# A change to a kernel

A Trainium2 kernel in raw Bass. Each change is traced through the code before it is run; then its result is given, and at the end why.

## The inputs

From the reference program:

~~~python
D_MODEL = 2048
BATCH = 1
SEQ = 256
DEPTH = 1
D_RNN = 2048
RNN_BLOCKS = 16
RNN_BLOCK_W = D_RNN // RNN_BLOCKS
CONV_W = 4
LRU_C = 8.0
HEAD_DIM = 128
HEADS_PER_GROUP = 8
DILATED_GROUPS = ((128, 1), (512, 4), (2048, 16))
N_GROUPS = len(DILATED_GROUPS)
N_ATTN_HEADS = N_GROUPS * HEADS_PER_GROUP
D_QKV = N_ATTN_HEADS * HEAD_DIM
D_ATTN_OUT = HEADS_PER_GROUP * HEAD_DIM
ATTN_BLOCK = 128
ROPE_THETA = 500000.0
ROT_DIM = HEAD_DIM // 4
NORM_EPS = 1e-6
SPLIT_SIZES = (D_RNN, D_RNN, D_QKV, D_QKV, D_QKV, D_ATTN_OUT, D_MODEL, D_MODEL)
D_IN_TOTAL = 2 * D_RNN + 3 * D_QKV + D_ATTN_OUT + 2 * D_MODEL
DEPTH_2 = 2
CTX_LEN = 256
GRID_W = 64
D_MIX = D_MODEL
ATT_WIDTH = D_MIX // 2
POOL_WIDTH = D_MIX // 4
CONV_WIDTH = D_MIX - ATT_WIDTH - POOL_WIDTH
ATT_HEADS = 8
ATT_HD = ATT_WIDTH // (2 * ATT_HEADS)
ATT_VD = 2 * ATT_HD
POOL_WINDOWS = (2, 4, 8, 16)
POOL_GROUPS = len(POOL_WINDOWS)
POOL_GD = POOL_WIDTH // POOL_GROUPS
CONV_K = 31
Q_BLOCK = 128
EPS = 1e-6
def setup_inputs(seed=0):
    out = dict(first_inputs(seed))
    for name, value in second_inputs(seed + 1).items():
        if name != "x":
            out[name + "_2"] = value
    return out
def setup_inputs(seed=0):
    import zlib
    import numpy as np
    out = dict(_drawn_inputs(seed))
    spreads = {}
    factors = {'b_rg': 8.0,
     'b_ig': 8.0,
     'ln_post_g': 3.881,
     'b_mod_2': 4.352,
     'norm_g_2': 5.092,
     'lambda_q1_2': 6.335,
     'lambda_k1_2': 6.06,
     'lambda_q2_2': 7.448,
     'lambda_k2_2': 64.0,
     'subln_g_2': 23.649,
     'pool_scale_2': 8.0,
     'b_dw_2': 34.087,
     'conv_ln_g_2': 32.185,
     'conv_ln_b_2': 64.0}
    for name, (base, spread) in spreads.items():
        noise = np.random.default_rng([zlib.crc32(name.encode()), seed]).standard_normal(out[name].shape)
        drawn = base * np.exp(spread * noise) if base else spread * noise
        out[name] = jnp.asarray(drawn.astype(out[name].dtype))
    for name, factor in factors.items():
        out[name] = (out[name] * factor).astype(out[name].dtype)
    return out
~~~

## The kernel

This version passes the check below. Parts that the changes do not touch are left out, as marked.

~~~python
from collections import namedtuple
from contextlib import ExitStack
import math
import concourse.bass as bass
from concourse import mybir
F32 = mybir.dt.float32
F32R = mybir.dt.float32r
ALU = mybir.AluOpType
ACT = mybir.ActivationFunctionType
AX = mybir.AxisListType
ds = bass.ds
P = 128
T = 256
NT = T // P
D = 2048
KT = D // P
CH = 512
EPS = 1e-6
D_RNN = 2048
HG = 8
# ... lines 21 to 35 left out
NCH = D // CH
# ... lines 37 to 41 left out
HP = H2 // 2
# ... lines 43 to 50 left out
SCALE2 = float(D // 2 // (2 * H2)) ** -0.5
STRAIGHT = 4
# ... lines 53 to 136 left out
        first = AT[h][2 * x.values * t]
# ... lines 138 to 155 left out
class Chain:
    def __init__(self, sem):
        self.sem, self.base, self.n = sem, 0, 0
    def link(self, ins):
        ins.then_inc(self.sem, 1)
        self.n += 1
        return self.base + self.n
    def wait(self, eng, value=None):
        eng.wait_ge(self.sem, self.base + self.n if value is None else value)
    def enter(self, step, per):
        self.first = self.base + self.n
# ... lines 167 to 171 left out
def build_program(nc, t, out):
    with ExitStack() as ctx:
        KB = 1024
        base = nc.sbuf_base + (-nc.sbuf_base) % 64
        def at(name, off, shape, dt=F32):
            return nc.alloc_sbuf_tensor_at(name, shape, dt, offset=base + off)
# ... lines 178 to 199 left out
        o_hi = at("o_hi", regO, [P, HG, T], F32R)
        o_lo = at("o_lo", regO + 8 * KB, [P, HG, T], F32R)
# ... lines 202 to 252 left out
        sm = at("sm", cm + 4096, [P, 64])
# ... lines 254 to 276 left out
        vc = at("vc", regO + 8 * KB, [P, NT, H2 * P])
        H = KB // 2
# ... lines 279 to 288 left out
        qkT2 = at("qkT2", rt + 57 * H, [P, 2, CH])
        prb = at("prb", rt + 65 * H, [P, 4, CH])
        prb_r = turned_view("prb", rt + 65 * H, [P, 4, CH])
        aT = at("aT", rt + 81 * H, [P, 8, P])
        o2s = at("o2s", rt + 89 * H, [P, 2, NT, P])
        rtmp2 = at("rtmp2", rt + 93 * H, [P, NT, CH])
        kcs = at("kcs", rt + 101 * H, [P, 2, T])
# ... lines 296 to 334 left out
        X = [ctx.enter_context(nc.psum_tensor(f"aux{a}", [P, CH], F32)) for a in range(4)]
        LNPRE, CONVW, CONVB, BRG, BIG = 0, 16, 80, 96, 112
# ... lines 337 to 345 left out
        roped, qkT_ps, qkT_sb, scores_ps, masked, negmax, probs = (
            sem(n) for n in ("roped", "qkT_ps", "qkT_sb", "scores_ps", "masked", "negmax", "probs"))
        pT_ps, pT_sb, pv_ps, og_ready, oT_ps, oT_hi, oT_lo = (
# ... lines 349 to 361 left out
            def at(self, name, value):
                use = self.use - (name == "roped")
                return self.sems[name], self.totals[name] * use + value
# ... lines 365 to 376 left out
        WHOLE = dict(
# ... lines 378 to 381 left out
            aT_ps=H2, aT_sb=2 * H2, pv_ps=H2, o_sb=H2, sq=2 * H2, ms=HP, sd=HP, og=4 * HP, oT_ps=HP, o_hi=HP, o_lo=HP,
# ... lines 383 to 509 left out
        def _(sp):
# ... lines 511 to 513 left out
            def tokens(m):
# ... lines 515 to 658 left out
                def link(ins):
                    nonlocal n
                    ins.then_inc(S["win"], 1)
                    n += 1
                    pool.wait_ge(*S.at("win", n))
# ... lines 664 to 685 left out
                        pool.tensor_copy(kcs[:, :, :], kc[:, 2 * p:2 * p + 2, :]).then_inc(S["keys_r"], 4)
# ... lines 687 to 749 left out
        def _(pe):
            def turn(dst, src):
                return pe.transpose(dst.bitcast(F32R), src, ident[:, :])
# ... lines 753 to 771 left out
            def scores(p, g):
                for h in range(2):
                    pe.wait_ge(qkT_sb, 6 * p + 2 * g + h + 1)
                    x = X[h]
                    pe.matmul(x[:, 0:P], qkT[:, h, 0:P], qkT[:, h, 2 * P:3 * P], start=True, stop=True)
                    pe.matmul(x[:, P:3 * P], qkT[:, h, P:2 * P], qkT[:, h, 2 * P:4 * P],
                              start=True, stop=True).then_inc(scores_ps, 1)
# ... lines 779 to 789 left out
            def pv(p, h):
                pe.wait_ge(pT_sb, 2 * p + h + 1)
                if h == 0:
                    pe.wait_ge(masked, 6 * p + 6)
                else:
                    pe.wait_ge(og_ready, 2 * p + 1)
                hs = slice(h * P, (h + 1) * P)
                o = X[2][:, P:2 * P]
                for g in range(NG):
                    pe.matmul(o, pT[:, 3 * g], vt[:, g, 0, hs], start=g == 0, stop=g == NG - 1)
                o = X[2][:, 2 * P:3 * P]
                for g in range(NG):
                    pe.matmul(o, pT[:, 3 * g + 1], vt[:, g, 0, hs], start=g == 0, stop=False)
                    last = pe.matmul(o, pT[:, 3 * g + 2], vt[:, g, 1, hs], start=False, stop=g == NG - 1)
                last.then_inc(pv_ps, 1)
            def t_o(p):
                pe.wait_ge(og_ready, 2 * p + 2)
                pe.wait_ge(pT_sb, 2 * p + 2)
                for h in range(2):
                    for m in range(NT):
                        last = turn(X[2][:, (2 * h + m) * P:(2 * h + m + 1) * P], og_r[:, m, h, :])
                last.then_inc(oT_ps, 1)
# ... lines 812 to 973 left out
            def context_keys(s):
                S = ST[s]
                q = QA(s)
                for c in range(4):
                    if c >= 2:
                        pe.wait_ge(*S.at("ev_act", c - 1))
                        pe.wait_ge(*S.at("ev_dve", c - 1))
                    else:
                        pair_free(s, c)
                    for g in range(8):
# ... lines 984 to 987 left out
                        if c in (1, 2) and g == 4:
                            pe.wait_ge(*S.at("ev_act", c))
                            pe.wait_ge(*S.at("ev_dve", c))
# ... lines 991 to 993 left out
            def stream(s):
# ... lines 995 to 999 left out
                def t_qk(p, first):
                    if rotary:
                        pe.wait_ge(*S.at("roped", 8 * (p + 1)))
                    else:
                        pe.wait_ge(*S.at("ev_dve", STRAIGHT + 2 * p + 1))
                        pe.wait_ge(*S.at("ev_act", STRAIGHT + 2 * p + 1))
                    for h in range(2):
# ... lines 1007 to 1013 stand in the diff
                                last = turn(X[h][:, (2 * j + m) * P:(2 * j + m + 1) * P], qk2_r[:, m, (2 * j + h) * P:(2 * j + h + 1) * P])
                        last.then_inc(S["qkT_ps"], 1)
                def scores(p, h):
                    if h == 0:
                        pe.wait_ge(*S.at("qkT_sb", 4 * p + 4))
                        pe.wait_ge(*S.at("keys_r", 4 * p + 4))
                        pe.wait_ge(*S.at("o_sb", 2 * p))
                    else:
                        pe.wait_ge(*S.at("aT_sb", 4 * p + 2))
                        pe.wait_ge(*S.at("o_hi", p))
                        pe.wait_ge(*S.at("o_lo", p))
# ... lines 1025 to 1040 stand in the diff
                        pe.wait_ge(*S.at("o_sb", 2 * p))
                    for m in range(NT):
                        for k in range(nk):
                            last = turn(X[m + h][:, k * P:(k + 1) * P], prb_r[:, m, k * P:(k + 1) * P])
                    last.then_inc(S["aT_ps"], 1)
                def pv(p, h):
                    pe.wait_ge(*S.at("aT_sb", 4 * p + 2 * h + 2))
                    if h == 0:
                        pe.wait_ge(*S.at("prob", 8 * p + 8))
                    else:
                        pe.wait_ge(*S.at("o_sb", 2 * p + 1))
                    pe.wait_ge(*S.at("ev_act", STRAIGHT + 2 * p + 2))
                    pe.wait_ge(*S.at("ev_dve", STRAIGHT + 2 * p + 2))
                    for m in range(NT):
                        for k in range(nk):
                            own = s != 0 and k < 2
                            v = vg[:, k, h * P:(h + 1) * P] if own else vc[:, k % 2, ds(256 * p + P * h, P)]
                            last = pe.matmul(X[3][:, (2 * h + m) * P:(2 * h + m + 1) * P], aT[:, 4 * m + k], v,
                                             start=k == 0, stop=k == nk - 1)
                    last.then_inc(S["pv_ps"], 1)
                def t_o(p):
                    pe.wait_ge(*S.at("og", 4 * p + 4))
                    for h in range(2):
                        for m in range(NT):
                            last = turn(X[2][:, (2 * h + m) * P:(2 * h + m + 1) * P], og2_r[:, h, m])
                    last.then_inc(S["oT_ps"], 1)
                q = QA(s)
                for n in range(32):
                    mod_visit(q + n)
                    if n == 20:
                        pe.wait_ge(*S.at("ev_dve", 2))
                        eight(0, stg_r, 0).then_inc(S["uT_ps"], 1)
                    if n == 28:
                        pe.wait_ge(*S.at("ev_dve", 3))
                        pe.wait_ge(*S.at("ev_act", 3))
# ... lines 1076 to 1078 left out
                    if g == 0 and c >= 2:
                        pe.wait_ge(*S.at("ev_act", c - 1))
                        pe.wait_ge(*S.at("ev_dve", c - 1))
                    elif g == 0:
                        pair_free(s, c)
                    products(pe, q, n, (c + flip) % 2, 2 * g, a_hi, a_lo, g == 0, g == 7)
                def iteration(p, level):
                    q = QP(s, p)
                    for n in range(SGP):
                        mod_visit(q + n)
                        if level == 0:
                            if n == 8:
                                pe.wait_ge(*S.at("ev_dve", 4))
# ... lines 1092 to 1094 left out
                                pe.wait_ge(*S.at("pool_in", 32))
                                pe.wait_ge(*S.at("up_r", 2))
                                if s:
                                    pe.wait_ge(mod_chunk, len(SUMS) - (s == 1))
                                for g in range(4):
# ... lines 1100 to 1106 stand in the diff
                                pe.wait_ge(*S.at("prob", 8 * (p - 1) + 4))
                                t_o(p - 2)
                            if n == 7:
                                scores(p - 1, 1)
                            if n == 12:
                                t_probs(p - 1, 1)
# ... lines 1113 to 1122 stand in the diff
                            pe.wait_ge(*S.at("ev_dve", STRAIGHT + 2 * p + (c - 1)))
                        products(pe, q, n, (c + flip) % 2, 2 * g, a_hi, a_lo, g == 0, g == 7)
                iteration(0, 0)
                iteration(1, 1)
                for p in range(2, HP):
                    iteration(p, 2)
                q, p = QT(s), HP - 1
# ... lines 1130 to 1136 stand in the diff
                        pe.wait_ge(*S.at("ev_act", EV))
                        pe.wait_ge(*S.at("ev_dve", EV))
                        for m in range(NT):
# ... lines 1140 to 1162 stand in the diff
                            for k in range(4):
                                pe.matmul(X[m][:, :], c_hi[:, k, tokens], wpw_hi[region][:, k], start=k == 0, stop=False)
                                pe.matmul(X[m][:, :], c_lo[:, k, tokens], wpw_hi[region][:, k], start=False, stop=False)
                                last = pe.matmul(X[m][:, :], c_hi[:, k, tokens], wpw_lo[region][:, k], start=False, stop=k == 3)
                        last.then_inc(S["pw_ps"], 1)
                        t_o(p)
# ... lines 1169 to 1176 left out
                    if n < 8:
                        if n == 0:
                            pe.wait_ge(*S.at("ev_act", EV - 1))
                            pe.wait_ge(*S.at("ev_dve", EV - 1))
                        products(pe, q, n, flip, 2 * n, a_hi, a_lo, n == 0, n == 7)
                        continue
                    c, j = OUT_ORDER[n - 8]
                    if j == 0:
# ... lines 1185 to 1187 left out
                        elif c == 1:
                            pe.wait_ge(*S.at("ev_act", EV + 1))
                            pe.wait_ge(*S.at("ev_dve", EV + 1))
                        else:
                            pe.wait_ge(*S.at("res", 2 * NT * (c - 2) + NT))
                    if j in (2, 3):
                        pe.wait_ge(*S.at("o_hi", j + 1))
                        pe.wait_ge(*S.at("o_lo", j + 1))
# ... lines 1196 to 1210 left out
        def _(act):
# ... lines 1212 to 1255 left out
            def softmax_exp(p):
                for h in range(2):
# ... lines 1258 to 1260 left out
                    act.activation(v0, v0, ACT.Exp, bias=small[:, 8 + 2 * h:9 + 2 * h],
                                   accum_out=small[:, 12 + 2 * h:13 + 2 * h]).then_inc(probs, 1)
                    act.activation(v1, v1, ACT.Exp, bias=small[:, 9 + 2 * h:10 + 2 * h],
                                   accum_out=small[:, 13 + 2 * h:14 + 2 * h]).then_inc(probs, 1)
# ... lines 1265 to 1279 left out
            def gate_sigmoids(p, rest):
                act.wait_ge(gates_ps, 2 * p + 1 + rest)
                for kind, j in [(1, 2), (1, 3)] if rest else [(0, 0), (0, 1), (0, 2), (0, 3), (1, 0), (1, 1)]:
                    bank = X[j // 2] if kind == 0 else X[2 - j // 2 * 2]
                    act.activation((ra, ib)[kind][:, j], bank[:, (j % 2) * T:(j % 2 + 1) * T], ACT.Sigmoid,
                                   bias=cols_a[:, ds((BRG, BIG)[kind] + 4 * p + j, 1)]).then_inc(gates_sb, 1)
# ... lines 1286 to 1412 left out
            def context_keys(s):
                S = ST[s]
                q = QA(s)
                for n in range(32):
# ... lines 1417 to 1426 left out
                    if n in (15, 23):
# ... lines 1428 to 1431 left out
                        for j in range(2):
                            act.activation(kc[:, 4 * c + 2 * j:4 * c + 2 * j + 2, :], pair_of(X[j], 0), ACT.Copy).then_inc(S["kT_sb"], 1)
                    if n == 27:
                        act.wait_ge(split_used, STR_SG[s] + 24)
                        act.wait_ge(mod_rows, rows_after(11, 4))
                        act.activation(vc[:, 1, 0:CH], acc[0][1][:, :], ACT.Copy).then_inc(S["ev_act"], 1)
            def stream(s):
# ... lines 1439 to 1444 left out
                def qkT_copy(p):
                    for h in range(2):
                        act.wait_ge(*S.at("qkT_ps", 2 * p + h + 1))
                        act.wait_ge(*S.at("sc_ps", 2 * p))
                        if s == 1 and p == 0 and h == 0:
                            act.wait_ge(mod_rows, OPS_BEFORE[11])
                        if s:
                            act.activation(kq_hi[h][:, 0:2 * T], X[h][:, :], ACT.Copy).then_inc(S["qkT_sb"], 1)
                            continue
                        if p == 0 and h == 0:
                            act.wait_ge(mod_rows, rows_after(9, 2))
                        act.activation(qkT2[:, h, 0:T], X[h][:, 0:T], ACT.Copy).then_inc(S["qkT_sb"], 1)
                        dst = kc[:, ds(2 * p + h, 1), :].rearrange("p a c -> p (a c)")
                        act.activation(dst, X[h][:, T:2 * T], ACT.Copy).then_inc(S["qkT_sb"], 1)
                    if s:
                        act.wait_ge(*(ST[0].at("qkT_sb", 2 * H2) if s == 1 else ST[2].at("kT_sb", 4)))
                        for h in range(2):
                            act.activation(kq_hi[h][:, 2 * T:], kc[:, 2 * p + h, :], ACT.Copy).then_inc(S["qkT_sb"], 1)
                def exps(p, h):
                    act.wait_ge(*S.at("nmax", 2 * p + h + 1))
                    act.wait_ge(*S.at("aT_ps", 2 * p + h))
# ... lines 1466 to 1471 stand in the diff
                    for m in range(NT):
                        act.activation(aT[:, 4 * m:4 * m + nk], X[m + h][:, 0:nk * P].rearrange("p (b c) -> p b c", b=nk),
                                       ACT.Copy).then_inc(S["aT_sb"], 1)
                def squares(p):
                    act.wait_ge(*S.at("o_sb", 2 * p + 2))
                    for h in range(2):
                        for m in range(NT):
                            act.activation(og2[:, h, m], o2s[:, h, m], ACT.Square,
                                           accum_out=sm[:, 24 + 2 * h + m:25 + 2 * h + m]).then_inc(S["sq"], 1)
                def roots(p):
                    act.wait_ge(*S.at("ms", p + 1))
                    act.activation(sm[:, 32:36], sm[:, 28:32], ACT.Sqrt).then_inc(S["sd"], 1)
                def o_high(p):
# ... lines 1485 to 1487 left out
                    act.activation(b_hi[:, ds(2 * p, 2), :], pair_of(X[2], 0), ACT.Copy).then_inc(S["o_hi"], 1)
                def vg_read(p, last):
                    act.wait_ge(split_used, HEAD_SG[s] + 16 + SGP * p)
                    act.wait_ge(*S.at("og", 4 * p))
                    act.wait_ge(*S.at("pv_ps", 2 * p))
                    for m in range(NT):
                        act.activation(vg[:, m, 256:512], pair[1][m][:, 256:512], ACT.Sigmoid).then_inc(S["vsig"], 1)
                    dst = vc[:, 1, ds(256 * p, 256)] if s == 0 else vg[:, 1, 0:256]
                    act.activation(dst, pair[1][1][:, 0:256], ACT.Copy).then_inc(S["ev_act"], 1)
                q = QA(s)
                for n in range(32):
                    hi(act, q, n)
                    if s == 0 and n == 3:
                        act.wait_ge(split_used, STR_SG[0])
                        act.activation(y_tc[:, 1, CH * (NCH - 1):], acc[1][1][:, :], ACT.Copy).then_inc(y_act, 1)
# ... lines 1503 to 1522 left out
                    if n == 18:
# ... lines 1524 to 1527 left out
                        act.activation(stg2[:, 1], pair[1][1][:, :], ACT.Sigmoid).then_inc(S["ev_act"], 1)
                    if n == 24:
                        act.wait_ge(*S.at("uT_ps", 1))
                        for j in range(2):
                            act.activation(upad[:, 2 * j:2 * j + 2, PADW:PADW + T], pair_of(X[j], 0), ACT.Copy).then_inc(S["upad_r"], 1)
                    if n == 26:
                        done(3)
                        act.activation(stg[:, 1], pair[0][1][:, :], ACT.Copy).then_inc(S["ev_act"], 1)
                    if n == 31:
                        act.wait_ge(*S.at("upT_ps", 1))
                        for j in range(2):
                            act.activation(upl[:, 2 * j:2 * j + 2, PADW:PADW + T], pair_of(X[j], 0), ACT.Copy).then_inc(S["up_r"], 1)
                def iteration(p, level):
                    q = QP(s, p)
                    for n in range(SGP):
                        hi(act, q, n)
                        if level == 0:
                            if n == 2:
                                done(4)
                                act.activation(stg2[:, 0], pair[1][0][:, :], ACT.Sigmoid)
                                act.activation(stg2[:, 1], pair[1][1][:, :], ACT.Sigmoid).then_inc(S["ev_act"], 1)
                            if n == 10:
                                act.wait_ge(*S.at("gpT_ps", 1))
                                for j in range(2):
                                    act.activation(gp[:, 2 * j:2 * j + 2, :], pair_of(X[j], 0), ACT.Copy).then_inc(S["gp_r"], 1)
                            if n == 13:
                                act.wait_ge(*S.at("yp", 4))
                                act.activation(b_hi[:, 8:12, :], win_a[:, :, 0:T], ACT.Copy).then_inc(S["yp_hi"], 1)
                        if level >= 1:
                            if level >= 2 and n == 1:
                                roots(p - 2)
# ... lines 1559 to 1572 stand in the diff
                            act.wait_ge(*S.at("qkT_ps", 2 * p))
                            act.activation(qk2[:, 1], pair[0][1][:, :], ACT.Copy).then_inc(S["ev_act"], 1)
                        if n == 15:
                            qkT_copy(p)
                            if level >= 1:
                                squares(p - 1)
# ... lines 1579 to 1581 left out
                    iteration(p, 2)
                q, p = QT(s), HP - 1
                for n in range(TAIL):
                    hi(act, q, n)
                    if n == 0:
                        roots(p - 1)
# ... lines 1588 to 1602 stand in the diff
                            act.activation(cT[:, 2 * j:2 * j + 2, :], pair_of(pair[1][j], 0), ACT.Copy).then_inc(S["cT_sb"], 1)
                        act.wait_ge(*S.at("cT_sb", 2))
                        for j in range(4):
                            g, b = LNG + 4 * l + j, LNB + 4 * l + j
                            i = act.activation(lnsig[:, j], cT[:, j], ACT.Sigmoid, scale=cols_b[:, g:g + 1], bias=cols_b[:, b:b + 1])
                        i.then_inc(S["conv_act"], 1)
                    if n == 10:
                        act.wait_ge(split_used, TAIL_SG[s] + 8)
                        act.activation(stg[:, 0], pair[0][0][:, :], ACT.Sigmoid)
                        act.activation(stg[:, 1], pair[0][1][:, :], ACT.Sigmoid).then_inc(S["ev_act"], 1)
                    if n == 11:
                        aT_copy(p, 1)
                    if n == 12:
                        act.wait_ge(*S.at("ln_y", 1))
                        act.activation(c_hi[:, :, :], cT[:, :, :], ACT.Copy).then_inc(S["conv_act"], 1)
                        act.wait_ge(*S.at("pw_in", 64))
                        for j in range(2):
                            act.activation(wpw_hi[region][:, 2 * j:2 * j + 2, :], wpw[region][:, 2 * j:2 * j + 2, :],
                                           ACT.Copy).then_inc(S["conv_act"], 1)
# ... lines 1622 to 1627 left out
                    if n == 19:
# ... lines 1629 to 1631 left out
                        elif s == 1:
                            act.wait_ge(gate_out, 16 * 10)
                        for j in range(2):
                            act.activation(b_hi[:, 12 + 2 * j:14 + 2 * j, :], pair_of(X[j], 0), ACT.Copy).then_inc(S["yc_hi"], 1)
# ... lines 1636 to 1641 left out
            def final_squares(c):
                act.wait_ge(*ST[3].at("res", 2 * NT * (c + 1)))
                cs = slice(CH * c, CH * (c + 1))
                for m in range(NT):
                    i = 24 + NT * c + m
                    act.activation(squares_out[1][:, m, cs], xo[:, m, cs], ACT.Square,
                                   accum_out=small[:, i:i + 1]).then_inc(ss_ready, 1)
# ... lines 1649 to 1668 left out
        def _(dve):
# ... lines 1670 to 1765 left out
            def row_max(p):
                dve.wait_ge(masked, 6 * p + 6)
                for h in range(2):
                    step.link(dve.tensor_reduce(small[:, 8 + 2 * h:9 + 2 * h], s_sb[:, h, :, 0:P], AX.XY, ALU.max, negate=True))
                    dve.tensor_reduce(small[:, 9 + 2 * h:10 + 2 * h], s_sb[:, h, :, P:3 * P], AX.XY, ALU.max,
                                      negate=True).then_inc(negmax, 1)
# ... lines 1772 to 2076 left out
                        dve.tensor_copy(stg[:, 0], acc[c % 2][0][:, :]).then_inc(S["ev_dve"], 1)
                    if n == 27:
                        dve.wait_ge(split_used, STR_SG[s] + 24)
                        dve.tensor_copy(vc[:, 0, 0:CH], acc[0][0][:, :]).then_inc(S["ev_dve"], 1)
            def stream(s, last_stage_end):
# ... lines 2082 to 2087 left out
                def rope(p):
                    dve.wait_ge(tables_in, 16 * 9)
                    dve.wait_ge(*S.at("ev_act", STRAIGHT + 2 * p + 1))
                    dve.wait_ge(*S.at("ev_dve", STRAIGHT + 2 * p + 1))
# ... lines 2092 to 2094 left out
                    step.wait(dve)
                    step.link(dve.tensor_tensor(v, v, cos, ALU.mult))
                    step.wait(dve)
                    half = lambda x, i: x[:, :, :].rearrange("p m (b c) -> p (m b) c", c=32)[:, :, 16 * i:16 * i + 16]
                    dve.tensor_tensor(half(qk2, 0), half(qk2, 0), half(rtmp2, 1), ALU.subtract).then_inc(S["roped"], 4)
                    dve.tensor_tensor(half(qk2, 1), half(qk2, 1), half(rtmp2, 0), ALU.add).then_inc(S["roped"], 4)
                def qk_low(p):
                    if p == 0:
                        dve.wait_ge(*S.at("gpT_ps", 1))
                    for h in range(2):
                        dve.wait_ge(*S.at("qkT_sb", 4 * p + h + 1))
                        dve.wait_ge(*S.at("sc_ps", 2 * p))
                        dve.tensor_tensor(kq_lo[h][:, 0:2 * T], X[h][:, :], kq_hi[h][:, 0:2 * T].bitcast(F32),
                                          ALU.subtract).then_inc(S["keys_r"], 1)
                def maxima(p, h):
                    dve.wait_ge(*S.at("sc_ps", 2 * p + h + 1))
                    for b in range(4):
                        step.link(dve.tensor_reduce(sm[:, 8 + b:9 + b], X[b][:, 0:nk * P], AX.X, ALU.max, negate=True))
                    step.wait(dve)
                    dve.tensor_scalar(sm[:, 12:16], sm[:, 8:12], SCALE2, None, ALU.mult).then_inc(S["nmax"], 1)
                def mix(p, h):
                    dve.wait_ge(*S.at("prob", 8 * p + 4 * h + 4))
                    step.link(dve.reciprocal(sm[:, 22:24], sm[:, 18:20]))
                    step.link(dve.scalar_tensor_tensor(out=sm[:, 52 + 2 * h:54 + 2 * h], in0=sm[:, 16:18], scalar=EPS, in1=sm[:, 16:18],
                                                       op0=ALU.mult, op1=ALU.mult))
                    step.wait(dve)
                    step.link(dve.scalar_tensor_tensor(out=sm[:, 22:24], in0=sm[:, 22:24], scalar=sm[:, 4:5], in1=sm[:, 16:18],
                                                       op0=ALU.mult, op1=ALU.mult))
                    step.wait(dve)
# ... lines 2124 to 2129 stand in the diff
                def means(p):
                    dve.wait_ge(*S.at("sq", 4 * p + 4))
                    dve.scalar_tensor_tensor(out=sm[:, 28:32], in0=sm[:, 24:28], scalar=1.0 / P, in1=sm[:, 52:56],
                                             op0=ALU.mult, op1=ALU.add).then_inc(S["ms"], 1)
                def gate_o(p):
                    dve.wait_ge(*S.at("sd", p + 1))
                    step.link(dve.reciprocal(sm[:, 36:40], sm[:, 32:36]))
                    step.wait(dve)
                    for h in range(2):
                        for m in range(NT):
                            dve.scalar_tensor_tensor(out=og2[:, h, m], in0=o2s[:, h, m], scalar=sm[:, 36 + 2 * h + m:37 + 2 * h + m],
                                                     in1=vg[:, m, 256 + P * h:256 + P * (h + 1)], op0=ALU.mult, op1=ALU.mult).then_inc(S["og"], 1)
                def o_low(p):
                    dve.wait_ge(*S.at("o_hi", p + 1))
                    k = ds(2 * p, 2)
                    dve.tensor_tensor(b_lo[:, k, :], pair_of(X[2]), b_hi[:, k, :].bitcast(F32), ALU.subtract).then_inc(S["o_lo"], 1)
                def vg_read(p):
                    dve.wait_ge(*S.at("vsig", 2 * p + 2))
                    dve.wait_ge(*S.at("ev_act", STRAIGHT + 2 * p + 2))
                    for m in range(NT):
                        step.link(dve.tensor_tensor(vg[:, m, 256:512], vg[:, m, 256:512], pair[1][m][:, 256:512], ALU.mult))
                    dst = vc[:, 0, ds(256 * p, 256)] if s == 0 else vg[:, 0, 0:256]
                    step.link(dve.tensor_copy(dst, pair[1][0][:, 0:256]))
                    step.wait(dve)
# ... lines 2154 to 2158 left out
                    i.then_inc(S["ev_dve"], 1)
# ... lines 2160 to 2178 left out
                for n in range(32):
# ... lines 2180 to 2189 left out
                        dve.tensor_copy(vc[:, 0, CH:2 * CH], acc[1][0][:, :]).then_inc(ST[2]["ev_dve"], 1)
# ... lines 2191 to 2194 left out
                        dve.tensor_copy(stg[:, 0], pair[0][0][:, :]).then_inc(S["ev_dve"], 1)
                    if n == 19:
                        dve.wait_ge(*S.at("ev_act", 2))
                        dve.wait_ge(*S.at("ev_dve", 1))
                        dve.tensor_tensor(stg[:, :, :], stg[:, :, :], stg2[:, :, :], ALU.mult).then_inc(S["ev_dve"], 1)
                    if n == 26:
                        done(3)
                        dve.wait_ge(*S.at("uT_ps", 1))
                        dve.tensor_copy(stg[:, 0], pair[0][0][:, :]).then_inc(S["ev_dve"], 1)
                    if n >= TAP_START:
                        taps(n - TAP_START)
                def iteration(p, level):
                    q = QP(s, p)
                    for n in range(SGP):
                        lo(dve, q, n)
                        mod_sides(q + n)
                        if level == 0:
                            if n == 3:
                                dve.wait_ge(*S.at("ev_act", 4))
                                step.link(dve.tensor_tensor(stg2[:, 0], stg2[:, 0], pair[1][0][:, :], ALU.mult))
                                dve.tensor_tensor(stg2[:, 1], stg2[:, 1], pair[1][1][:, :], ALU.mult).then_inc(S["ev_dve"], 1)
# ... lines 2216 to 2226 left out
                                dve.tensor_tensor(b_lo[:, 8:12, :], win_a[:, :, 0:T], b_hi[:, 8:12, :].bitcast(F32),
                                                  ALU.subtract).then_inc(S["yp_lo"], 1)
                        if level >= 1:
                            if level >= 2 and n == 0:
                                means(p - 2)
# ... lines 2232 to 2250 stand in the diff
                            dve.tensor_copy(qk2[:, 0], pair[0][0][:, :]).then_inc(S["ev_dve"], 1)
                            if not rotary:
                                dve.wait_ge(*S.at("ev_dve", STRAIGHT + 2 * p + 1))
                        if n == 12:
                            if rotary:
# ... lines 2256 to 2262 stand in the diff
                iteration(1, 1)
                for p in range(2, HP):
                    iteration(p, 2)
                def conv_norm(n):
                    if n == 5:
# ... lines 2268 to 2270 left out
                        step.wait(dve)
                        for m in range(NT):
                            dve.bn_aggr(sm[:, 48 + 2 * m:50 + 2 * m], bns[:, m]).then_inc(S["bn"], 1)
                        dve.wait_ge(*S.at("bn", 2))
                        var = sm[:, 48:52].rearrange("p (m v) -> p m v", v=2)[:, :, 1]
                        dve.tensor_scalar(sm[:, 40:42], var, EPS, None, ALU.add).then_inc(S["bn"], 1)
                    if n == 6:
                        dve.wait_ge(*S.at("ln_sd", 1))
                        seq(dve.reciprocal(sm[:, 46:48], sm[:, 44:46]))
                        for m in range(NT):
                            i = dve.tensor_scalar(tcy[:, m], pair[1][m][:, :], sm[:, 48 + 2 * m:49 + 2 * m], sm[:, 46 + m:47 + m],
                                                  ALU.subtract, ALU.mult)
                            step.link(i) if m == 0 else i.then_inc(S["ln_n"], 1)
                    if n == 10:
                        dve.wait_ge(*S.at("cT_sb", 2))
                        for j in range(4):
                            g, b = LNG + 4 * l + j, LNB + 4 * l + j
                            i = dve.tensor_scalar(cz[:, j], cT[:, j], cols_b[:, g:g + 1], cols_b[:, b:b + 1], ALU.mult, ALU.add)
                            step.link(i) if j < 3 else i.then_inc(S["ln_z"], 1)
                    if n == 11:
                        dve.wait_ge(*S.at("conv_act", 1))
                        step.wait(dve)
                        dve.wait_ge(*S.at("ln_z", 1))
                        dve.tensor_tensor(cT[:, :, :], cz[:, :, :], lnsig[:, :, :], ALU.mult).then_inc(S["ln_y"], 1)
                def residual(c):
# ... lines 2296 to 2298 left out
                    cs = slice(CH * c, CH * (c + 1))
# ... lines 2300 to 2302 left out
                    for m in range(NT):
                        dve.tensor_tensor(xo[:, m, cs], xo[:, m, cs], ytmp[:, m], ALU.add).then_inc(S["res"], 1)
# ... lines 2305 to 2309 left out
                q, p = QT(s), HP - 1
                for n in range(TAIL):
                    lo(dve, q, n)
                    mod_sides(q + n)
                    if n == 0:
# ... lines 2315 to 2331 stand in the diff
                        dve.wait_ge(*S.at("ev_act", EV + 1))
# ... lines 2333 to 2339 stand in the diff
                    if n in (13, 14):
                        j = n - 13
                        dve.wait_ge(*S.at("conv_act", j + 3))
                        dve.tensor_tensor(wpw_lo[region][:, 2 * j:2 * j + 2, :], wpw[region][:, 2 * j:2 * j + 2, :],
                                          wpw_hi[region][:, 2 * j:2 * j + 2, :].bitcast(F32), ALU.subtract).then_inc(S["pw_lo"], 1)
# ... lines 2345 to 2348 left out
                    if n == 17:
                        dve.wait_ge(*S.at("pw_ps", 1))
                        dve.wait_ge(*S.at("ev_dve", EV + 1))
# ... lines 2352 to 2355 left out
                    if n == 19:
                        for j in range(2):
                            dve.wait_ge(*S.at("yc_hi", j + 1))
                            k = slice(12 + 2 * j, 14 + 2 * j)
# ... lines 2360 to 2381 left out
            sums = small[:, 24:24 + NT * NCH].rearrange("p (c m) -> p m c", m=NT)
# ... lines 2383 to 2392 left out
def constants():
    import numpy as np
    pos = np.arange(T, dtype=np.float32)
    inv = np.exp(np.float32(-math.log(500000.0)) * np.arange(16, dtype=np.float32) * np.float32(2.0 / 32)).astype(np.float32)
# ... lines 2397 to 2448 left out
~~~

## The check

Each version is built for the chip and then run in the instruction-level simulator with its race detector on. The run must end, and the outputs must be finite and agree with the reference within bounds. A version can fail by a data race, a semaphore race, a deadlock, NaN or inf, wrong values, a read of memory that it has not written, or a refusal by the build. The simulator fills memory that was never written with NaN and refuses most reads of bytes that still belong to an earlier tile.

## Change 1, to the kernel above

~~~diff
--- before.py
+++ after.py
@@ -1007,7 +1007,7 @@
                         if h == 0 and first:
                             pe.wait_ge(*S.at("gp_r", 2))
                             pe.wait_ge(*S.at("yp", 4))
-                        if h == 1 and not first:
+                        if h == (0 if s == 0 else 1) and not first:
                             pe.wait_ge(*S.at("aT_sb", 4 * p))
                         for j in range(2):
                             for m in range(NT):
@@ -1025,16 +1025,43 @@
                     parts = ((kq_hi[h], kq_hi[h]), (kq_hi[h], kq_lo[h]), (kq_lo[h], kq_hi[h]))
                     for m in range(NT):
                         tokens = slice(m * P, (m + 1) * P)
-                        if s == 0:
-                            for comp in range(2):
-                                r = slice(64 * comp, 64 * comp + 64)
-                                last = pe.matmul(X[2 * comp + m][:, 0:T], qkT2[r, h, tokens], kcs[r, h, :], start=True, stop=True)
-                            continue
                         for i, (q_part, k_part) in enumerate(parts):
                             for comp in range(2):
                                 r = slice(64 * comp, 64 * comp + 64)
                                 last = pe.matmul(X[2 * comp + m][:, :], q_part[r, tokens], k_part[r, T:3 * T], start=i == 0, stop=i == 2)
                     last.then_inc(S["sc_ps"], 1)
+                def scores_both(p):
+                    pe.wait_ge(*S.at("qkT_sb", 4 * p + 4))
+                    pe.wait_ge(*S.at("keys_r", 4 * p + 4))
+                    pe.wait_ge(*S.at("o_sb", 2 * p))
+                    if p >= 2:
+                        pe.wait_ge(*S.at("o_hi", p - 1))
+                        pe.wait_ge(*S.at("o_lo", p - 1))
+                    for h in range(2):
+                        for m in range(NT):
+                            for comp in range(2):
+                                r = slice(64 * comp, 64 * comp + 64)
+                                last = pe.matmul(X[2 * comp + m][:, h * T:(h + 1) * T], qkT2[r, h, m * P:(m + 1) * P], kcs[r, h, :],
+                                                 start=True, stop=True)
+                    last.then_inc(S["sc_ps"], 2)
+                def t_probs_both(p):
+                    pe.wait_ge(*S.at("mixed", 4 * p + 4))
+                    for m in range(NT):
+                        for h in range(2):
+                            for k in range(2):
+                                last = turn(X[m][:, (2 * h + k) * P:(2 * h + k + 1) * P], prb_r[:, m, h * T + k * P:h * T + (k + 1) * P])
+                    last.then_inc(S["aT_ps"], 2)
+                def pv_both(p):
+                    pe.wait_ge(*S.at("aT_sb", 4 * p + 4))
+                    pe.wait_ge(*S.at("prob", 8 * p + 8))
+                    pe.wait_ge(*S.at("ev_act", STRAIGHT + 2 * p + 2))
+                    pe.wait_ge(*S.at("ev_dve", STRAIGHT + 2 * p + 2))
+                    for h in range(2):
+                        for m in range(NT):
+                            for k in range(2):
+                                last = pe.matmul(X[3][:, (2 * h + m) * P:(2 * h + m + 1) * P], aT[:, 4 * m + 2 * h + k],
+                                                 vc[:, k, ds(256 * p + P * h, P)], start=k == 0, stop=k == 1)
+                    last.then_inc(S["pv_ps"], 2)
                 def t_probs(p, h):
                     pe.wait_ge(*S.at("mixed", 4 * p + 2 * h + 2))
                     if h == 1:
@@ -1100,7 +1127,15 @@
                                     last = pe.matmul(X[2 + g // 2][:, (g % 2) * T:(g % 2 + 1) * T], wpl[:, g],
                                                      upl[:, g, PADW:PADW + T], start=True, stop=True)
                                 last.then_inc(S["pool_ps"], 1)
-                        if level >= 1:
+                        if s == 0 and level >= 1:
+                            if level >= 2 and n == 7:
+                                pe.wait_ge(*S.at("prob", 8 * p))
+                                t_o(p - 2)
+                            if n == 7:
+                                t_probs_both(p - 1)
+                            if n == 12:
+                                pv_both(p - 1)
+                        elif level >= 1:
                             if n == 5:
                                 t_probs(p - 1, 0)
                             if level >= 2 and n == 5:
@@ -1113,10 +1148,10 @@
                                 pv(p - 1, 0)
                         if n == (14 if level else 13):
                             t_qk(p, level == 0)
-                        if level >= 1 and n == 14:
+                        if s and level >= 1 and n == 14:
                             pv(p - 1, 1)
                         if n == 15:
-                            scores(p, 0)
+                            scores(p, 0) if s else scores_both(p)
                         c, g = n // 8, n % 8
                         if g == 0:
                             pe.wait_ge(*S.at("ev_act", STRAIGHT + 2 * p + (c - 1)))
@@ -1130,7 +1165,7 @@
                 for n in range(TAIL - (LAST if s == 3 else 0)):
                     mod_visit(q + n)
                     if n == 3:
-                        pe.wait_ge(*S.at("prob", 8 * p + 4))
+                        pe.wait_ge(*S.at("prob", 8 * p + (4 if s else 8)))
                         t_o(p - 1)
                     if n == 3:
                         pe.wait_ge(*S.at("conv", 4))
@@ -1140,23 +1175,24 @@
                             for j in range(4):
                                 last = turn(acc[1 - flip][m][:, j * P:(j + 1) * P], cacc_r[:, j, m * P:(m + 1) * P])
                         last.then_inc(S["cb_ps"], 1)
-                    if n == 4:
+                    if s and n == 4:
                         t_probs(p, 0)
                     if n == 6:
-                        scores(p, 1)
+                        scores(p, 1) if s else t_probs_both(p)
                     if n == 7:
                         pe.wait_ge(*S.at("ln_n", 1))
                         for j in range(4):
                             for m in range(NT):
                                 last = turn(acc[1 - flip][j // 2][:, (2 * (j % 2) + m) * P:(2 * (j % 2) + m + 1) * P], tcy_r[:, m, j * P:(j + 1) * P])
                         last.then_inc(S["cT_ps"], 1)
-                    if n == 8:
+                    if s and n == 8:
                         pv(p, 0)
-                    if n == 10:
+                    if s and n == 10:
                         t_probs(p, 1)
                     if n == 12:
-                        pv(p, 1)
+                        pv(p, 1) if s else pv_both(p)
                     if n == 16:
+                        pe.wait_ge(*S.at("aT_sb", 16))
                         pe.wait_ge(*S.at("pw_lo", 3))
                         for m in range(NT):
                             tokens = slice(m * P, (m + 1) * P)
@@ -1466,6 +1502,19 @@
                     for b in range(4):
                         act.activation(prb[:, b, 0:nk * P], X[b][:, 0:nk * P], ACT.Exp, bias=sm[:, 12 + b:13 + b], scale=SCALE2,
                                        accum_out=sm[:, 16 + b:17 + b]).then_inc(S["prob"], 1)
+                def exps_both(p):
+                    act.wait_ge(*S.at("nmax", 2 * p + 2))
+                    act.wait_ge(*S.at("aT_ps", 2 * p))
+                    for h in range(2):
+                        for b in range(4):
+                            act.activation(prb[:, b, h * T:(h + 1) * T], X[b][:, h * T:(h + 1) * T], ACT.Exp,
+                                           bias=sm[:, 56 + 2 * b + h:57 + 2 * b + h], scale=SCALE2,
+                                           accum_out=sm[:, 16 - 4 * h + b:17 - 4 * h + b]).then_inc(S["prob"], 1)
+                def aT_copy_both(p):
+                    act.wait_ge(*S.at("aT_ps", 2 * p + 2))
+                    act.wait_ge(*S.at("pv_ps", 2 * p))
+                    for m in range(NT):
+                        act.activation(aT[:, 4 * m:4 * m + 4], X[m][:, :].rearrange("p (b c) -> p b c", b=4), ACT.Copy).then_inc(S["aT_sb"], 2)
                 def aT_copy(p, h):
                     act.wait_ge(*S.at("aT_ps", 2 * p + h + 1))
                     act.wait_ge(*S.at("pv_ps", 2 * p + h))
@@ -1559,14 +1608,14 @@
                             if n == 2:
                                 vg_read(p - 1, False)
                             if n == 3:
-                                exps(p - 1, 0)
-                            if level >= 2 and n == 6:
+                                exps(p - 1, 0) if s else exps_both(p - 1)
+                            if level >= 2 and n == (6 if s else 8):
                                 o_high(p - 2)
-                            if n == 7:
-                                aT_copy(p - 1, 0)
-                            if n == 10:
+                            if n == (7 if s else 9):
+                                aT_copy(p - 1, 0) if s else aT_copy_both(p - 1)
+                            if s and n == 10:
                                 exps(p - 1, 1)
-                            if n == 14:
+                            if s and n == 14:
                                 aT_copy(p - 1, 1)
                         if n == 11:
                             act.wait_ge(split_used, HEAD_SG[s] + 8 + SGP * p)
@@ -1588,15 +1637,16 @@
                     if n == 1:
                         vg_read(p, True)
                     if n == 2:
-                        exps(p, 0)
+                        exps(p, 0) if s else exps_both(p)
                     if n == 4:
                         o_high(p - 1)
                     if n == 5:
-                        aT_copy(p, 0)
+                        if s:
+                            aT_copy(p, 0)
                         act.wait_ge(*S.at("bn", 3))
                         act.activation(sm[:, 44:46], sm[:, 40:42], ACT.Sqrt).then_inc(S["ln_sd"], 1)
                     if n == 8:
-                        exps(p, 1)
+                        exps(p, 1) if s else aT_copy_both(p)
                     if n == 9:
                         act.wait_ge(*S.at("cT_ps", 1))
                         for j in range(2):
@@ -2124,6 +2174,31 @@
                     for m in range(NT):
                         dve.scalar_tensor_tensor(out=prb[:, m, 0:nk * P], in0=prb[:, 2 + m, 0:nk * P], scalar=sm[:, 22 + m:23 + m],
                                                  in1=prb[:, m, 0:nk * P], op0=ALU.mult, op1=ALU.add).then_inc(S["mixed"], 1)
+                def maxima_both(p):
+                    dve.wait_ge(*S.at("sc_ps", 2 * p + 2))
+                    for b in range(4):
+                        step.link(dve.tensor_reduce(sm[:, 56 + 2 * b:58 + 2 * b], X[b][:, :].rearrange("p (h c) -> p h c", h=2), AX.X,
+                                                    ALU.max, negate=True))
+                    step.wait(dve)
+                    dve.tensor_scalar(sm[:, 56:64], sm[:, 56:64], SCALE2, None, ALU.mult).then_inc(S["nmax"], 2)
+                def mix_both(p):
+                    for h in range(2):
+                        inv, sums = sm[:, 22 - 12 * h:24 - 12 * h], 16 - 4 * h
+                        dve.wait_ge(*S.at("prob", 8 * p + 4 * h + 4))
+                        step.link(dve.reciprocal(inv, sm[:, sums + 2:sums + 4]))
+                        step.link(dve.scalar_tensor_tensor(out=sm[:, 52 + 2 * h:54 + 2 * h], in0=sm[:, sums:sums + 2], scalar=EPS,
+                                                           in1=sm[:, sums:sums + 2], op0=ALU.mult, op1=ALU.mult))
+                        step.wait(dve)
+                        step.link(dve.scalar_tensor_tensor(out=inv, in0=inv, scalar=sm[:, 4:5], in1=sm[:, sums:sums + 2],
+                                                           op0=ALU.mult, op1=ALU.mult))
+                        step.wait(dve)
+                        for m in range(NT):
+                            dve.scalar_tensor_tensor(out=prb[:, m, h * T:(h + 1) * T], in0=prb[:, 2 + m, h * T:(h + 1) * T],
+                                                     scalar=sm[:, 22 - 12 * h + m:23 - 12 * h + m], in1=prb[:, m, h * T:(h + 1) * T],
+                                                     op0=ALU.mult, op1=ALU.add).then_inc(S["mixed"], 1)
+                def o_copy_both(p):
+                    dve.wait_ge(*S.at("pv_ps", 2 * p + 2))
+                    dve.tensor_copy(o2s[:, :].rearrange("p h m c -> p (h m c)"), X[3][:, :]).then_inc(S["o_sb"], 2)
                 def o_copy(p, h):
                     dve.wait_ge(*S.at("pv_ps", 2 * p + h + 1))
                     dve.tensor_copy(o2s[:, h].rearrange("p m c -> p (m c)"), X[3][:, T * h:T * h + T]).then_inc(S["o_sb"], 1)
@@ -2232,19 +2307,21 @@
                             if level >= 2 and n == 1:
                                 gate_o(p - 2)
                             if n == 2:
-                                maxima(p - 1, 0)
+                                maxima(p - 1, 0) if s else maxima_both(p - 1)
                             if n == 3:
                                 vg_read(p - 1)
-                            if n == 4:
+                            if s and n == 4:
                                 mix(p - 1, 0)
-                            if level >= 2 and n == 7:
+                            if s == 0 and n == 5:
+                                mix_both(p - 1)
+                            if level >= 2 and n == (7 if s else 9):
                                 o_low(p - 2)
-                            if n == 9:
+                            if s and n == 9:
                                 maxima(p - 1, 1)
-                            if n == 11:
+                            if s and n == 11:
                                 mix(p - 1, 1)
                             if n == 13:
-                                o_copy(p - 1, 0)
+                                o_copy(p - 1, 0) if s else o_copy_both(p - 1)
                         if n == 10:
                             dve.wait_ge(split_used, HEAD_SG[s] + 8 + SGP * p)
                             dve.wait_ge(*S.at("qkT_ps", 2 * p))
@@ -2256,7 +2333,7 @@
                                 rope(p)
                         if s and n == 15:
                             qk_low(p)
-                        if level >= 1 and n == 15:
+                        if s and level >= 1 and n == 15:
                             o_copy(p - 1, 1)
                         taps(32 - TAP_START + SGP * p + n)
                 iteration(0, 0)
@@ -2315,17 +2392,19 @@
                         means(p - 1)
                         gate_o(p - 1)
                     if n == 1:
-                        maxima(p, 0)
+                        maxima(p, 0) if s else maxima_both(p)
                     if n == 2:
                         vg_read(p)
-                    if n == 3:
+                    if s and n == 3:
                         mix(p, 0)
+                    if s == 0 and n == 4:
+                        mix_both(p)
                     if n == 5:
                         o_low(p - 1)
                     conv_norm(n)
-                    if n == 7:
+                    if s and n == 7:
                         maxima(p, 1)
-                    if n == 9:
+                    if s and n == 9:
                         mix(p, 1)
                         o_copy(p, 0)
                     if n == 11:
@@ -2333,7 +2412,7 @@
                         step.link(dve.tensor_tensor(stg[:, 0], stg[:, 0], pair[0][0][:, :], ALU.mult))
                         dve.tensor_tensor(stg[:, 1], stg[:, 1], pair[0][1][:, :], ALU.mult).then_inc(S["ev_dve"], 1)
                     if n == 12:
-                        o_copy(p, 1)
+                        o_copy(p, 1) if s else o_copy_both(p)
                     if n == 13:
                         dve.wait_ge(*S.at("conv_act", 2))
                         dve.tensor_tensor(c_lo[:, :, :], cT[:, :, :], c_hi[:, :, :].bitcast(F32), ALU.subtract).then_inc(S["pw_lo"], 1)
~~~

### Trace

1. Diff, in order.
   - `t_qk`: the `aT_sb` wait moves to h = 0 for s = 0.
   - `scores`: its s = 0 branch goes.
   - PE gains `scores_both` (X[0..3], both halves, `sc_ps` +2), `t_probs_both` (X[0], X[1], `aT_ps` +2) and `pv_both` (X[3], `pv_ps` +2).
   - PE schedule for s = 0: `t_o` and `t_probs_both` at n = 7, `pv_both` at 12, `scores_both` at 15. Tail: 3, 6, 12, plus `aT_sb` 16 at n = 16 for every s.
   - ACT: `exps_both` (prb, sm 12:20, reads sm 56:64), `aT_copy_both` (`aT_sb` 2+2), moved slots.
   - DVE: `maxima_both` (sm 56:64, `nmax` +2), `mix_both` (sm 10:12, 22:24, 52:56), `o_copy_both` (`o_sb` +2), moved slots.

2. `t_qk` hunk. For s = 0, `aT_copy_both(p-1)` reads X[0] and X[1] and brings `aT_sb` to 4p. `t_qk(p)` writes X[0] first and now waits 4p at h = 0; at p = 1 that is 4, at p = 3 it is 12. At p = 0 `first` uses `gp_r` and `yp` instead. Covered.

3. `scores_both` banks. The target is `X[2 * comp + m][:, h * T:(h + 1) * T]`. Comp 0 (rows 0-63) always goes to X[0], X[1]; comp 1 (rows 64-127) to X[2], X[3]. Do two row tiles meet in one bank? No, each bank sees one row tile. The second `start=True` in a bank clears bits of the first half; the Trainium skill's PSUM page says that clears bits and leaves data, and no group here spans two matmuls. Harmless.

4. `scores_both` waits, p = 2. `qkT_sb` 12 frees X[0], X[1] and fills `qkT2`. `keys_r` 12 fills `kcs`. `o_sb` 4 means `o_copy_both(1)` has read X[3]. X[2] was last written by `t_o(0)`, read by `o_high(0)` and `o_low(0)`; the wait is `o_hi` 1 and `o_lo` 1, which they give. At p = 1 no `t_o` has run, so `if p >= 2` is right. At p = 3 the value is 2, matching `t_o(1)`.

5. Is `sc_ps` still 2 per p for the waits `2 * p` in `qkT_copy`? One +2 gives 2p+2. The hidden pool line guarding `kcs` is left out; the printed totals do not change.

6. `maxima_both`: `sm[:, 56 + 2 * b:58 + 2 * b]` gets the two halves of X[b]; the last slice is 62:64 of 64. Four links, `step.wait`, then the scaling with `nmax` +2. `exps_both` waits 2p+2 and reads bias `56 + 2b + h`: the same layout. Rewriting at p+1 follows `sc_ps` 2p+4, behind `o_sb`, `pv_both` and `prob` 8p+8, so the old biases are read. Other users of columns 56:64 are in left-out lines; the printed code names none.

7. `exps_both` sums. h = 0 writes 16:20, h = 1 writes 12:16. `mix_both` uses sums = 16 then 12, inv 22:24 then 10:12. Inside each h the reciprocal is linked and waited before it is scaled, and the scaled value before it is a scalar operand. The `prob` waits 8p+4 and 8p+8 match ACT's order. Could the next exps overwrite prb or sums early? It waits `aT_ps` 2p, after `mixed` 4p. Closed.

8. prb and aT extents. For s = 0 prb now uses columns 256:512 and aT all eight blocks. prb is [P,4,512], 8 KiB from 65H to 81H; aT is 4 KiB from 81H to 89H, so both fit their allocations. Whether a left-out tenant shares those extra bytes cannot be read here.

9. `t_probs_both(p)` waits `mixed` 4p+4: all eight exps and both maxima have read X[0], X[1]. Block (2h+k) of X[m] becomes `aT[:, 4m+2h+k]`, exactly what `pv_both` reads. `pv_both` waits `aT_sb` 4p+4, both copies. X[3] was last read by exps, covered by `prob` 8p+8. Its four groups open and close one after another. `o_copy_both` flattens (h m c), block 2h+m. Correct. aT reuse is guarded by `pv_ps` 2p.

10. `t_o(p-2)` at n = 7, p = 2: `prob` 16 means exps of p = 0 and 1 have read X[2]. `og` 4 comes from `gate_o(0)` on DVE at n = 1. og2 is rewritten by `squares(1)` after `o_sb` 4, behind `pv_both(1)`, which PE issues after `t_o(0)`; matmuls complete in program order per the TensorE page.

11. Deadlock, a middle iteration. DVE 2 maxima, ACT 3 exps, DVE 5 mix, PE 7 turns, ACT 8 `o_high`, ACT 9 `aT_copy_both`, DVE 9 `o_low`, PE 12 pv, DVE 13 `o_copy_both`, PE 14 `t_qk`, ACT 15, PE 15 scores. Each wait looks to an equal or earlier slot. Consumer lag in this list is at least one, PE's scores at 15 apart, as with `t_o` 5 and `o_high` 6 before. At n = 15 PE waits for ACT's `qkT_copy`, which waits only for PE's n = 14. No cycle.

12. Tail, p = 3. DVE 1 maxima (`sc_ps` 8), ACT 2 exps, PE 3 `prob` 32 then `t_o(2)`, DVE 4 mix, ACT 4 `o_high(2)`, DVE 5 `o_low(2)`, PE 6 turns, ACT 8 copy, PE 12 `pv_both`, DVE 12 `o_copy_both`. No cycle. At n = 16, `aT_sb` 16 equals the total `2 * H2`, since eight heads are used; it is reachable for s = 0 (4·4) and for the others.

13. Removed wait: old `scores(p, 1)` in the tail held `o_hi`/`o_lo` p. Does `t_o(3)` overwrite X[2] before `o_low(2)` has read it? `t_o(3)` waits `og` 16 from `gate_o(3)`, later on DVE than `o_low(2)`, which itself waited for `o_hi` 3. The PSUM page gives VectorE a strict FIFO, and the Vector page says a next op starts when the pipe is empty, so the read is over. The `pw_lo` wait is also a later DVE increment. Closed.

14. Totals: `prob` 8, `mixed` 4, `aT_ps` 2, `aT_sb` 4, `pv_ps` 2, `o_sb` 2, `nmax` 2 per p are all unchanged, so later uses of `S.at` start right.

15. Weighing: the riskiest new access is `t_o(3)` on X[2] after a lost wait, closed by `og` behind `o_low` on DVE. Unseen tenants of sm 56:64, of the wider prb/aT and of the X banks under `mod_visit` are the remaining doubt. The forecast is a pass.

Verdict before the run: it passes the check (chance of passing: 73 in 100).

### Result

The version failed with a data race.

~~~text
PsumBankConflict: PSUM bank conflict (core 0): PE WRITE(aux0) and the earlier Activation READ(aux0) both use PSUM bank 4, partitions 0-31, and nothing orders them: the earlier instruction is Activation instruction #979 and engine PE is only synchronized with Activation instructions through #977.
Prior Instruction I-17870 : ACT Activation wait:S[s_pv_ps]>=8 out=[dt.float32@aT_176_set:[[1024, 128], [1, 512]]] in=[dt.float32@aux0_set:[[512, 128], [1, 512]], 0, 1, 0] func=ActivationFunctionType.Copy  update:S[s_aT_sb]++1
Current Instruction I-11193 :  PE Matmult wait:S[s_o_lo]>=4 out=[dt.float32@aux0_set:[[512, 128], [1, 512]]] in=[dt.float32r@kq_hi1_181_set+256:[[768, 64], [1, 512]], dt.float32r@kq_hi1_181_set:[[768, 64], [1, 128]]] start_tensor_calc=True stop_tensor_calc=False tile_size=(64, 128) tile_position=(0, 0) 
~~~

## Trying a fix

The later access is PE's first matmul of `scores(0, 1)` in stream 1 (`kq_hi1`, `s_o_lo` at 4). The earlier one is ACT's `aT_copy(0, 0)` there: it waits `s_pv_ps` at 8, reads aux0 and adds 1 to `s_aT_sb`. PE's `aT_sb` wait asks for 16 + 2 = 18 and should count both copies. Stream 0 already leaves 18: `aT_copy_both` adds 2 for each m, 4 per p, 16 in all, and the tail's `if n == 11: aT_copy(p, 1)` still runs for every s and adds 2. The change guarded `aT_copy(p, 0)` and moved `exps(p, 1)` but left this call, against `WHOLE`'s `aT_sb=2 * H2`. A repair can drop the surplus copy at its source; raising the total would keep a stray read of X[1] and X[2] and would not fit streams 1 and 3, which add 16. The other printed per-head tail calls are guarded or replaced for s = 0.

~~~diff
--- before.py
+++ after.py
@@ -1661,5 +1661,5 @@
                         act.activation(stg[:, 0], pair[0][0][:, :], ACT.Sigmoid)
                         act.activation(stg[:, 1], pair[0][1][:, :], ACT.Sigmoid).then_inc(S["ev_act"], 1)
-                    if n == 11:
+                    if s and n == 11:
                         aT_copy(p, 1)
                     if n == 12:
~~~

Stream 0 now ends with `aT_sb` at 16, so 18 in stream 1 is reached only after both copies of `aT_copy(0, 0)`, and PE is ordered after the read of aux0. No remaining stream 0 wait needs more than 16. The guard adds no access. The remaining risk is a second fault that the early stop hid, likely in left-out users of sm 56:64 or of the wider prb and aT extents; that keeps the chance below certainty. Chance of passing: 84 in 100.

The patched version passed the check.

The run confirms that the leftover call was the fault; the patched version was not run on a chip. The patch cures it at the source and gives up nothing of the change: streams 1 and 3 keep `aT_copy(p, 1)`, and stream 0 keeps `aT_copy_both`. One word is wrong: the change did not move `exps(p, 1)`. The line at n = 8, `exps(p, 1) if s else aT_copy_both(p)`, only takes it from stream 0.

## Why change 1 failed

The rule that decides the case is in `self.totals[name] * use + value`: each use of a semaphore starts from the declared totals of the uses before it (`roped` leaves out stream 0), so a use that a later one follows must add exactly that much. Before the change, the per-head copies met the total in every stream, and the wait in `scores(p, 1)` could not pass before both copies had read their banks.

The PSUM page of the Trainium skill says that TensorE and ScalarE on one bank and quadrant at once raise `PSUM_COLLISION` and spoil data, so a chip run in which the two overlap is harmed (not run).

The trace in hindsight. No step visited the unchanged block `if n == 11:` / `aT_copy(p, 1)`, printed in the tail of ACT. Step 12 listed ACT's tail as 2, 4, 8 and called `aT_sb` 16 "reachable" from 4·4. Reaching a value was checked, but not that nothing goes past it. Step 14 then said every total is unchanged, which does not hold for `aT_sb` in stream 0. Counting each call of `aT_copy` and `aT_copy_both` with s = 0 would have shown it.

Step 13 leaned on the Vector page for the pipe being empty before the next op. That page says an op that is not held starts earlier and that the gap is no data-visibility fence, so the step was closed too loosely. The checker did not object there, and the patched version leaves those lines alone. Step 11 also says that `qkT_copy` waits only for PE's n = 14; it waits for `sc_ps` at 2p as well, which PE gave one iteration earlier, so this closes no cycle.

To carry over. When a change replaces a per-item call by a combined one for some streams, search every remaining call of the old function under that stream, unchanged lines included, and, where a later use of the semaphore follows, sum its increments to exactly the per-use total, since a surplus satisfies the next use's waits early.
